# Gated-DeltaNet half-layer: decay matrix, key and query lengths, masking, and the DRAM round trip of the block inverse rescheduled across engines

A Trainium2 kernel in Tile, reviewed for correctness before it was run.

## The reference

~~~python
import math
import jax
import jax.numpy as jnp
from jax import lax
import numpy as np
D_MODEL = 1024
BATCH = 1
SEQ = 256
DEPTH = 4
N_MIXERS = 3
MOBA_HEADS = 8
MOBA_HEAD_DIM = D_MODEL // MOBA_HEADS
MOBA_BLOCK = 256
MOBA_TOPK = 3
MOBA_Q_BLOCK = 64
SCONV_WIDTH = 3
GDN_HEADS = 8
GDN_HEAD_DIM = D_MODEL // GDN_HEADS
GDN_CONV_WIDTH = 4
GDN_CHUNK = 64
FFN_DIM = 2816
FFN_CONV_WIDTH = 3
NORM_EPS = 1e-6
NEG_INF = -1e30
N_MOBA = (DEPTH + 2) // 3
N_SCONV = (DEPTH + 1) // 3
N_GDN = DEPTH // 3
kernel_name = 'hybrid_moba_shortconv_gdn_convffn'
def rmsnorm(x, g):
    xf = x.astype(jnp.float32)
    y = xf * lax.rsqrt(jnp.mean(xf * xf, axis=-1, keepdims=True) + NORM_EPS)
    return (y * g.astype(jnp.float32)).astype(x.dtype)
def l2norm(x):
    return x * lax.rsqrt(jnp.sum(x * x, axis=-1, keepdims=True) + NORM_EPS)
def causal_dwconv(x, w):
    width = w.shape[0]
    seq = x.shape[1]
    xp = jnp.pad(x, ((0, 0), (width - 1, 0), (0, 0)))
    out = w[width - 1] * x
    for k in range(width - 1):
        out = out + w[k] * xp[:, k:k + seq]
    return out
def alibi_slopes(n_heads):
    return jnp.exp2(-8.0 * jnp.arange(1, n_heads + 1, dtype=jnp.float32) / n_heads)
def moba_attention(h, w_qkv, w_o):
    bsz, seq, _ = h.shape
    nh, hd, blk, qb = MOBA_HEADS, MOBA_HEAD_DIM, MOBA_BLOCK, MOBA_Q_BLOCK
    qkv = (h @ w_qkv).reshape(bsz, seq, 3, nh, hd)
    q, k, v = [jnp.swapaxes(qkv[:, :, i], 1, 2) for i in range(3)]
    n_blk = -(-seq // blk)
    pad = n_blk * blk - seq
    k_blocks = jnp.pad(k, ((0, 0), (0, 0), (0, pad), (0, 0))).reshape(bsz, nh, n_blk, blk, hd)
    v_blocks = jnp.pad(v, ((0, 0), (0, 0), (0, pad), (0, 0))).reshape(bsz, nh, n_blk, blk, hd)
    k_mean = jnp.mean(k_blocks.astype(jnp.float32), axis=3)
    n_top = min(MOBA_TOPK, n_blk)
    slopes = alibi_slopes(nh)
    scale = hd ** -0.5
    n_qb = seq // qb
    q_chunks = jnp.moveaxis(q.reshape(bsz, nh, n_qb, qb, hd), 2, 0)
    b_idx = jnp.arange(bsz)[:, None, None, None]
    h_idx = jnp.arange(nh)[None, :, None, None]
    blk_ids = jnp.arange(n_blk)
    offs = jnp.arange(blk)
    def attend(args):
        c, qc = args
        pos_q = c * qb + jnp.arange(qb)
        own = (c * qb) // blk
        gate = jnp.einsum('bhqd,bhnd->bhqn', qc.astype(jnp.float32), k_mean)
        gate = jnp.where(blk_ids < own, gate, NEG_INF)
        _, sel = lax.top_k(gate, n_top)
        sel_ok = jnp.arange(n_top) < own
        k_sel = k_blocks[b_idx, h_idx, sel]
        v_sel = v_blocks[b_idx, h_idx, sel]
        k_own = lax.dynamic_index_in_dim(k_blocks, own, axis=2, keepdims=False)
        v_own = lax.dynamic_index_in_dim(v_blocks, own, axis=2, keepdims=False)
        s_sel = jnp.einsum('bhqd,bhqjkd->bhqjk', qc, k_sel).astype(jnp.float32) * scale
        dist_sel = (pos_q[:, None, None] - (sel[..., None] * blk + offs)).astype(jnp.float32)
        s_sel = s_sel - slopes[:, None, None, None] * dist_sel
        s_sel = jnp.where(sel_ok[:, None], s_sel, NEG_INF)
        dist_own = pos_q[:, None] - (own * blk + offs)[None, :]
        s_own = jnp.einsum('bhqd,bhkd->bhqk', qc, k_own).astype(jnp.float32) * scale
        s_own = s_own - slopes[:, None, None] * dist_own.astype(jnp.float32)
        s_own = jnp.where(dist_own >= 0, s_own, NEG_INF)
        scores = jnp.concatenate([s_sel.reshape(bsz, nh, qb, n_top * blk), s_own], axis=-1)
        p = jax.nn.softmax(scores, axis=-1).astype(v.dtype)
        p_sel = p[..., :n_top * blk].reshape(bsz, nh, qb, n_top, blk)
        p_own = p[..., n_top * blk:]
        return (jnp.einsum('bhqjk,bhqjkd->bhqd', p_sel, v_sel)
                + jnp.einsum('bhqk,bhkd->bhqd', p_own, v_own))
    o = lax.map(attend, (jnp.arange(n_qb), q_chunks))
    o = jnp.moveaxis(o, 0, 2).reshape(bsz, nh, seq, hd)
    o = jnp.swapaxes(o, 1, 2).reshape(bsz, seq, nh * hd)
    return o @ w_o
def short_conv_mixer(h, w_in, conv_w, w_out):
    d = D_MODEL
    proj = h @ w_in
    b_gate, c_gate, xv = proj[..., :d], proj[..., d:2 * d], proj[..., 2 * d:]
    return (b_gate * causal_dwconv(c_gate * xv, conv_w)) @ w_out
def gated_deltanet(h, w_in, conv_w, a_log, dt_bias, norm_w, w_o):
    bsz, seq, _ = h.shape
    nh, dh, cs = GDN_HEADS, GDN_HEAD_DIM, GDN_CHUNK
    d = nh * dh
    f32 = jnp.float32
    proj = h @ w_in
    qkv = jax.nn.silu(causal_dwconv(proj[..., :3 * d], conv_w))
    z = proj[..., 3 * d:4 * d].reshape(bsz, seq, nh, dh).astype(f32)
    b_logit = proj[..., 4 * d:4 * d + nh].astype(f32)
    a_in = proj[..., 4 * d + nh:].astype(f32)
    q, k, v = [qkv[..., i * d:(i + 1) * d].reshape(bsz, seq, nh, dh).astype(f32) for i in range(3)]
    q = l2norm(q) * (dh ** -0.5)
    k = l2norm(k)
    beta = jax.nn.sigmoid(b_logit)
    g = -jnp.exp(a_log.astype(f32)) * jax.nn.softplus(a_in + dt_bias.astype(f32))
    n_ch = seq // cs
    def chunks(t):
        t = jnp.moveaxis(t, 2, 1)
        return t.reshape((bsz, nh, n_ch, cs) + t.shape[3:])
    q, k, v, beta, g = chunks(q), chunks(k), chunks(v), chunks(beta), chunks(g)
    gc = jnp.cumsum(g, axis=-1)
    idx = jnp.arange(cs)
    incl = idx[:, None] >= idx[None, :]
    strict = idx[:, None] > idx[None, :]
    diff = gc[..., :, None] - gc[..., None, :]
    decay = jnp.where(incl, jnp.exp(jnp.where(incl, diff, 0.0)), 0.0)
    k_beta = k * beta[..., None]
    v_beta = v * beta[..., None]
    a_mat = jnp.where(strict, jnp.einsum('bhnid,bhnjd->bhnij', k_beta, k) * decay, 0.0)
    eye = jnp.eye(cs, dtype=f32)
    t_mat = lax.linalg.triangular_solve(a_mat + eye, jnp.broadcast_to(eye, a_mat.shape),
                                        left_side=True, lower=True, unit_diagonal=True)
    u = t_mat @ v_beta
    w = t_mat @ (k_beta * jnp.exp(gc)[..., None])
    attn = jnp.where(incl, jnp.einsum('bhnid,bhnjd->bhnij', q, k) * decay, 0.0)
    q_dec = q * jnp.exp(gc)[..., None]
    g_last = gc[..., -1]
    k_dec = k * jnp.exp(g_last[..., None] - gc)[..., None]
    state_decay = jnp.exp(g_last)
    def step(state, inp):
        q_i, k_i, u_i, w_i, a_i, sd_i = inp
        v_new = u_i - w_i @ state
        o_i = q_i @ state + a_i @ v_new
        state = state * sd_i[..., None, None] + jnp.einsum('bhck,bhcv->bhkv', k_i, v_new)
        return state, o_i
    xs = (jnp.moveaxis(q_dec, 2, 0), jnp.moveaxis(k_dec, 2, 0), jnp.moveaxis(u, 2, 0),
          jnp.moveaxis(w, 2, 0), jnp.moveaxis(attn, 2, 0), jnp.moveaxis(state_decay, 2, 0))
    state0 = jnp.zeros((bsz, nh, dh, dh), f32)
    _, o = lax.scan(step, state0, xs)
    o = jnp.moveaxis(o, 0, 2).reshape(bsz, nh, seq, dh)
    o = jnp.swapaxes(o, 1, 2)
    o = o * lax.rsqrt(jnp.mean(o * o, axis=-1, keepdims=True) + NORM_EPS) * norm_w.astype(f32)
    o = o * jax.nn.silu(z)
    return o.reshape(bsz, seq, d).astype(h.dtype) @ w_o
def conv_ffn(h, w_up, conv_w, w_down):
    u = causal_dwconv(h @ w_up, conv_w)
    gate, up = u[..., :FFN_DIM], u[..., FFN_DIM:]
    return (jax.nn.silu(gate) * up) @ w_down
def setup_inputs(seed: int = 0) -> dict:
    key = jax.random.key(seed)
    ks = jax.random.split(key, 24)
    f32 = jnp.float32
    d = D_MODEL
    def dense(k, shape):
        return jax.random.normal(k, shape, f32) * (shape[-2] ** -0.5)
    def gain(k, shape):
        return 1.0 + 0.02 * jax.random.normal(k, shape, f32)
    def conv(k, shape):
        return jax.random.normal(k, shape, f32) * (shape[-2] ** -0.5)
    dt = jnp.exp(jax.random.uniform(ks[14], (N_GDN, GDN_HEADS), f32, math.log(1e-3), math.log(1e-1)))
    return {
        'x': jax.random.normal(ks[0], (BATCH, SEQ, d), f32),
        'mix_norm': gain(ks[1], (DEPTH, d)),
        'ffn_norm': gain(ks[2], (DEPTH, d)),
        'final_norm': gain(ks[3], (d,)),
        'moba_w_qkv': dense(ks[4], (N_MOBA, d, 3 * d)),
        'moba_w_o': dense(ks[5], (N_MOBA, d, d)),
        'sconv_w_in': dense(ks[6], (N_SCONV, d, 3 * d)),
        'sconv_conv': conv(ks[7], (N_SCONV, SCONV_WIDTH, d)),
        'sconv_w_out': dense(ks[8], (N_SCONV, d, d)),
        'gdn_w_in': dense(ks[9], (N_GDN, d, 4 * d + 2 * GDN_HEADS)),
        'gdn_conv': conv(ks[10], (N_GDN, GDN_CONV_WIDTH, 3 * d)),
        'gdn_a_log': jnp.log(jax.random.uniform(ks[11], (N_GDN, GDN_HEADS), f32, 1.0, 16.0)),
        'gdn_dt_bias': dt + jnp.log(-jnp.expm1(-dt)),
        'gdn_norm': gain(ks[12], (N_GDN, GDN_HEAD_DIM)),
        'gdn_w_o': dense(ks[13], (N_GDN, d, d)),
        'ffn_w_up': dense(ks[15], (DEPTH, d, 2 * FFN_DIM)),
        'ffn_conv': conv(ks[16], (DEPTH, FFN_CONV_WIDTH, 2 * FFN_DIM)),
        'ffn_w_down': dense(ks[17], (DEPTH, FFN_DIM, d)),
    }
def reference(x, mix_norm, ffn_norm, final_norm, moba_w_qkv, moba_w_o, sconv_w_in, sconv_conv,
              sconv_w_out, gdn_w_in, gdn_conv, gdn_a_log, gdn_dt_bias, gdn_norm, gdn_w_o,
              ffn_w_up, ffn_conv, ffn_w_down):
    for i in range(DEPTH):
        kind, j = i % N_MIXERS, i // N_MIXERS
        h = rmsnorm(x, mix_norm[i])
        if kind == 0:
            h = moba_attention(h, moba_w_qkv[j], moba_w_o[j])
        elif kind == 1:
            h = short_conv_mixer(h, sconv_w_in[j], sconv_conv[j], sconv_w_out[j])
        else:
            h = gated_deltanet(h, gdn_w_in[j], gdn_conv[j], gdn_a_log[j], gdn_dt_bias[j],
                               gdn_norm[j], gdn_w_o[j])
        x = x + h
        x = x + conv_ffn(rmsnorm(x, ffn_norm[i]), ffn_w_up[i], ffn_conv[i], ffn_w_down[i])
    return rmsnorm(x, final_norm)
_drawn_inputs = setup_inputs
def setup_inputs(seed=0):
    import zlib
    import numpy as np
    out = dict(_drawn_inputs(seed))
    spreads = {}
    factors = {}
    for name, (base, spread) in spreads.items():
        noise = np.random.default_rng([zlib.crc32(name.encode()), seed]).standard_normal(out[name].shape)
        drawn = base * np.exp(spread * noise) if base else spread * noise
        out[name] = jnp.asarray(drawn.astype(out[name].dtype))
    for name, factor in factors.items():
        out[name] = (out[name] * factor).astype(out[name].dtype)
    return out
~~~

## The kernel before

This version passed the check below.

Parts that the change does not touch are left out, as marked.

~~~python
from contextlib import ExitStack
import numpy as np
import concourse.bass as bass
import concourse.tile as tile
from concourse import mybir
from concourse._compat import with_exitstack
F32 = mybir.dt.float32
F32R = mybir.dt.float32r
AF = mybir.ActivationFunctionType
ALU = mybir.AluOpType
PSUM = bass.MemoryType.PSUM
P = 128
D = 1024
T = 256
DEPTH = 4
KB = D // P
H = 8
FFN = 2816
FB = FFN // P
EPS = 1e-6
CH = 8
CW = CH * P
N_MOBA, N_SCONV, N_GDN = 2, 1, 1
G_H = 4
BLK = 16
NB = 6
GDN_FILL = "q0 q1 q2 q3 q4 q5 q6 q7 v0 z0 v1 v2 v3 z1 z2 z3"
PRIO = (1, 0)
WARM = 5
OUT = [slice(0, 1), slice(1, 3), slice(3, 5), slice(5, 7), slice(7, 8)]
TILE = 0.327
SCALED = 5
LAG = 1.75
L_HEAD, L_SOFTMAX, L_TURN, L_MIX, L_READY = 3.5, 9.0, 1.0, 2.5, 0.5
L_QK, L_V, L_LEN, L_SYS, L_BLOCKS, L_JOIN, L_XI, L_PM, L_OUT = 6.0, 6.0, 1.0, 0.5, 6.0, 13.0, 1.0, 2.5, 1.0
PV_MIX = 0
PV_FFN = PV_MIX + DEPTH * KB
PV_FIN = PV_FFN + DEPTH * KB
PV_SC = PV_FIN + KB
PV_GC = PV_SC + 3 * KB
PV_FC = PV_GC + 4 * 3 * KB
PV_GN = PV_FC + DEPTH * 3 * 2 * FB
PV_N = PV_GN + 1
C_ID = 0
C_ONE = C_ID + P
C_BASE = C_ONE + P
C_TRI = C_BASE + 3 * P
C_NEG = C_TRI + P
C_BD = C_NEG + P
C_LV = C_BD + P
C_UP = C_LV + P
C_EO = C_UP + P
C_ST = C_EO + 2
C_N = C_ST + 2 * H
def constants():
    i = np.arange(P)
    c = np.zeros((P, C_N), np.float32)
    c[:, C_ID:C_ID + P] = np.eye(P)
    c[:, C_ONE:C_ONE + P] = 1.0
    dist0 = i[:, None] - i[None, :]
    dist1 = P + i[:, None] - np.arange(2 * P)[None, :]
    base = np.concatenate([dist0, dist1], 1).astype(np.float32)
    c[:, C_BASE:C_BASE + 3 * P] = np.where(base >= 0, base, 1e33)
    c[:, C_TRI:C_TRI + P] = i[:, None] <= i[None, :]
    c[:, C_NEG:C_NEG + P] = np.where(i[None, :] >= i[:, None], 0.0, -1e30)
    c[:, C_ST:C_ST + 2 * H] = i[:, None] % (2 * H) == np.arange(2 * H)[None, :]
    b = i // BLK
    c[:, C_BD:C_BD + P] = b[:, None] // 2 == b[None, :] // 2
    lower = (b[:, None] == b[None, :] + 1) & (b[:, None] % 2 == 1)
    c[:, C_LV:C_LV + P] = np.where(lower, -1.0, 0.0)
    c[:, C_UP:C_UP + P] = lower.T
    c[:, C_EO:C_EO + 2] = b[:, None] % 2 == np.arange(2)[None, :]
    return c
def plan(n_k, *cuts):
    return [(g, ks) for groups, cut in cuts for ks in (range(cut), range(cut, n_k)) for g in groups if ks]
PAIRS = [(n, n + 1) for n in range(0, KB, 2)]
PLAN_ALL = plan(KB, (PAIRS, KB))
PLAN_HALVES = plan(KB, (PAIRS, KB // 2))
PLAN_DOWN = plan(FB, (PAIRS[:2], FB - 5), (PAIRS[2:3], FB), ([(KB - 2,), (KB - 1,)], FB))
QK_GROUPS = [(0, 1)] + [(h,) for h in range(2, H)]
class Stream:
    RAW, AHEAD, FINE = 4, 5, 4
# ... lines 83 to 91 left out
    def load_piece(self):
        c = self.loaded
        if c < self.n:
            if self.piece == 0:
                self.raw[c] = self.pool.tile([P, CW], F32, name="wraw", bufs=self.RAW)
            s = self.pieces(c)[self.piece]
            self.nc.sync.dma_start(out=self.raw[c][:, s], in_=self.dram[c][:, s])
            self.piece += 1
            if self.piece == len(self.pieces(c)):
                self.loaded, self.piece = c + 1, 0
                if c >= 8 and self.later:
                    out, src = self.later.pop(0)
                    self.nc.sync.dma_start(out=out, in_=src)
    def load(self):
        c = self.loaded
        while self.loaded == c and c < self.n:
            self.load_piece()
    def convert(self):
        c = self.split
        if c < self.n:
# ... lines 112 to 114 left out
            hi = self.pool.tile([P, CW], F32R, name="whi", bufs=self.AHEAD + 1)
            lo = self.pool.tile([P, CW], F32R, name="wlo", bufs=self.AHEAD + 1)
            for s in self.pieces(c):
                self.nc.scalar.copy(hi[:, s], raw[:, s])
                self.nc.vector.tensor_sub(lo[:, s], raw[:, s], hi[:, s].bitcast(F32))
            self.parts[c] = (hi, lo)
            self.split += 1
            self.load()
    def take(self, n=1):
        c, o = divmod(self.at, CH)
        if o == 0:
            self.parts.pop(c - 1, None)
            while self.split < min(self.n, c + self.AHEAD):
                self.convert()
# ... lines 129 to 132 left out
class Weave:
    def __init__(self):
        self.t, self.done, self.steps = 0.0, {}, []
    def set(self, name, lag=0.0):
        self.done[name] = self.t + lag
    def add(self, step):
        self.steps.append([self.t, step])
    def due(self, at):
        return max((self.done.get(n, 1e9) for n in at), default=self.t) if isinstance(at, tuple) else at
    def pump(self):
        while True:
            step = next((s for s in self.steps if self.due(s[0]) <= self.t), None)
            if step is None:
                return
            try:
# ... lines 148 to 168 left out
def trunk(ctx: ExitStack, tc: tile.TileContext, xT, wstream, pvec, cst, wba, hv, out):
    nc = tc.nc
    V, S, G = nc.vector, nc.scalar, nc.gpsimd
    keep = ctx.enter_context(tc.tile_pool(name="keep", bufs=1))
    wpool = ctx.enter_context(tc.tile_pool(name="wpool", bufs=1))
    psum = ctx.enter_context(tc.tile_pool(name="psum", bufs=1, space=PSUM))
    tmp = ctx.enter_context(tc.tile_pool(name="tmp", bufs=2))
    x = keep.tile([P, KB, T], F32, name="x")
    xht = keep.tile([P, KB, T], F32R, name="xh")
    xlt = keep.tile([P, KB, T], F32R, name="xl")
    xh, xl = [[z[:, k, :] for k in range(KB)] for z in (xht, xlt)]
    pv = keep.tile([P, PV_N], F32, name="pv")
    cs = keep.tile([P, C_N], F32, name="cs")
    xg = []
    half8 = keep.tile([P, 2, 8], F32, name="half8")
    V.memset(half8[:, 0], -0.5)
    V.memset(half8[:, 1], 0.5)
    warm = keep.tile([P, 8], F32, name="warm")
# ... lines 187 to 200 left out
    PE = Tensor()
    idle = keep.tile([P, T], F32, name="idle")
    V.memset(idle, 0.0)
    for _ in range(WARM):
        PE.matmul(psum.tile([P, 512], F32, name="sm", bufs=4)[:, :T], lhsT=idle[:, :P], rhs=idle,
                  start=True, stop=True)
    def after(inst):
        tc.add_manual_dep(inst.ins, PE.last.ins.name, mybir.DependencyInfo(
# ... lines 209 to 212 left out
    def bank(tag, bufs=4):
        return psum.tile([P, 512], F32, name=tag, bufs=bufs)
# ... lines 215 to 227 left out
    def squares(n, apart=KB):
        if n == 0:
            sums.clear()
        sq = tmp.tile([P, T], F32, name="sq", bufs=5)
# ... lines 232 to 238 left out
    class Norm:
        def steps(self, copy=True):
# ... lines 241 to 249 left out
            ms = tmp.tile([P, 2], F32, name="ms")
            V.tensor_scalar(ms, ps[:, 0:2], 1.0 / D, EPS, op0=ALU.mult, op1=ALU.add)
            self.rt = tmp.tile([P, 2], F32, name="rt")
# ... lines 253 to 259 left out
            if copy:
                self.rb = tmp.tile([P, T], F32, name="rb")
# ... lines 262 to 290 left out
    def pairs(z):
        return z.rearrange("p (g t) -> p g t", g=2)
    def residual(n_k, rh, rl, gain, order, needs=None):
        pss = {}
        for blocks, ks in order:
# ... lines 296 to 328 left out
    def ffn(l, gain):
        base = PV_FC + l * 3 * 2 * FB
        nm = Norm()
        with tc.tile_pool(name=f"ffn{l}", bufs=1) as pool:
            aw = pool.tile([P, FB, 2, T], F32R, name="aw")
            xs = pool.tile([P, KB, 2, T], F32R, name="xs")
            def scaled():
                yield 0, ("norm",)
                for k in range(KB):
                    t = pool.tile([P, T], F32, name="t", bufs=2)
# ... lines 339 to 343 left out
            def gate(j, pss):
                yield 0, ("norm",)
                u = pool.tile([P, 2, T], F32, name="u", bufs=2)
# ... lines 347 to 352 left out
                y = pool.tile([P, 2, T], F32, name="y", bufs=2)
# ... lines 354 to 357 left out
                a = pool.tile([P, T], F32, name="a", bufs=2)
# ... lines 359 to 375 left out
    def moba(gain):
        scale = P ** -0.5
        nm = Norm()
        with tc.tile_pool(name="moba", bufs=1) as pool:
            rq = pool.tile([P, 2, T], F32, name="rq")
            pT = pool.tile([P, H, 3, P], F32, name="pT")
            v = pool.tile([P, 2, D], F32, name="v")
            oh = pool.tile([P, H, T], F32R, name="oh")
            ol = pool.tile([P, H, T], F32R, name="ol")
            rows = (slice(0, P), slice(P, 3 * P))
            def head(h, ps):
# ... lines 387 to 390 left out
                qk = pool.tile([P, 2, T], F32, name="qk", bufs=2)
                V.tensor_mul(qk, pairs(ps), rq)
                nb = pool.tile([P, 3 * P], F32, name="nb", bufs=2)
# ... lines 394 to 398 left out
                p = pool.tile([P, 3 * P], F32, name="p", bufs=2)
                st = pool.tile([P, 6], F32, name="st", bufs=2)
# ... lines 401 to 415 left out
            def mix(half, pss):
# ... lines 417 to 419 left out
                for h in range(4 * half, 4 * half + 4):
                    yield 0, (f"p{h}",)
                    po = bank("sm")
                    hs = slice(h * P, (h + 1) * P)
                    PE.matmul(po[:, :T], lhsT=v[:, 0, hs], rhs=pT[:, h, 0:2, :], start=True, stop=False)
# ... lines 425 to 428 left out
            def fill():
# ... lines 430 to 432 left out
                for hs in QK_GROUPS:
                    pss = [bank("mm") for _ in hs]
                    yield from products(pss, range(KB), KB, xh, xl)
                    if hs[0] == 0:
                        wv.add(nm.steps())
                    for h, ps in zip(hs, pss):
                        wv.add(head(h, ps))
                for half in range(2):
                    pss = [bank("mm") for _ in range(2)]
                    for k in range(KB):
# ... lines 443 to 448 left out
                        yield 4 * TILE
                    wv.add(mix(half, pss))
                yield from residual(H, [oh[:, h, :] for h in range(H)], [ol[:, h, :] for h in range(H)], gain,
                                    PLAN_HALVES, {0: ("o0",), KB // 2: ("o1",)})
            wv.run(fill())
    def sconv(gain):
        nm = Norm()
        with tc.tile_pool(name="sconv", bufs=1) as pool:
            r2 = pool.tile([P, T], F32, name="r2")
            yw = pool.tile([P, KB, 2, T], F32R, name="yw")
            def gate(j, pcx, pb):
# ... lines 460 to 462 left out
                c = pool.tile([P, T], F32, name="c", bufs=2)
                V.tensor_mul(c, pcx[:, :T], r2)
                V.tensor_mul(c, c, pcx[:, T:])
                y = pool.tile([P, T], F32, name="y", bufs=2)
# ... lines 467 to 470 left out
            def fill():
                for j in range(KB):
                    pcx, pb = bank("mm"), bank("mm")
                    yield from products([pcx], range(KB), KB, xh, xl)
                    if j == 0:
                        wv.add(nm.steps())
                    yield from product(pb[:, :T], KB, xh, xl)
                    wv.add(gate(j, pcx, pb))
                yield from residual_wide(KB, [side_by_side(yw[:, j]) for j in range(KB)], gain, PLAN_ALL)
            wv.run(fill())
    def gdn(gain):
        nm = Norm()
        NS = 2 * G_H
        with tc.tile_pool(name="gdn", bufs=1) as pool, \
                tc.tile_pool(name="gdn_dram", bufs=2, space=bass.MemoryType.DRAM) as dram:
            wb = pool.tile([P, KB, 2 * H], F32, name="wb")
            hp = pool.tile([P, 2 * H], F32, name="hp")
            nc.sync.dma_start(out=wb, in_=wba)
            nc.sync.dma_start(out=hp, in_=hv)
            ws2 = pool.tile([P, KB, 4 * H], F32R, name="ws2")
            S.copy(ws2[:, :, :2 * H], wb)
            V.tensor_sub(ws2[:, :, 2 * H:], wb, ws2[:, :, :2 * H].bitcast(F32))
            bt = pool.tile([P, 2, H], F32, name="bt")
            g = pool.tile([P, 2, H], F32, name="g")
            gc = pool.tile([P, 3, H], F32, name="gc")
            dl = pool.tile([P, H], F32, name="dl")
            eg = pool.tile([P, H], F32, name="eg")
            neg = pool.tile([P, H], F32, name="neg")
            yh, yl = {}, {}
            def big(dt=F32):
                return pool.tile([P, NS, P], dt, name="big", bufs=NB)
            def taps(q, h):
                return [PV_GC + k * 3 * KB + q * KB + h for k in (3, 2, 1, 0)]
            def gates():
                e = pool.tile([P, 2, H], F32, name="e")
                ea = pool.tile([P, H], F32, name="ea")
                pg = bank("sm")
                for k in range(KB):
                    PE.matmul(pg[:4 * H, :T], lhsT=ws2[:, k, :], rhs=xh[k], start=(k == 0), stop=False)
                    PE.matmul(pg[:4 * H, :T], lhsT=ws2[:, k, :], rhs=xl[k], start=False, stop=(k == KB - 1))
                yield 1.75, ("norm",)
                gs = pool.tile([4 * H, T], F32, name="gs")
                S.copy(gs, pg[:4 * H, :T])
                yield 0, LAG
                pba = bank("sm")
                for t in range(2):
                    PE.matmul(pba[:, t * 16:(t + 1) * 16], lhsT=gs[:, t * P:(t + 1) * P],
                              rhs=cs[:4 * H, C_ST:C_ST + 2 * H], start=True, stop=True)
                for t in range(2):
                    V.tensor_scalar(bt[:, t, :], pba[:, t * 16:t * 16 + H], nm.rt[:, t:t + 1], None, op0=ALU.mult)
                    V.scalar_tensor_tensor(g[:, t, :], pba[:, t * 16 + H:t * 16 + 16], nm.rt[:, t:t + 1], hp[:, H:],
                                           op0=ALU.mult, op1=ALU.add)
                yield 0.1, 0
                S.activation(bt, bt, AF.Exp, scale=-1.0)
                S.activation(e, g, AF.Abs)
                S.activation(e, e, AF.Exp, scale=-1.0)
                S.activation(ea, hp[:, :H], AF.Exp)
                S.activation(e, e, AF.Ln, bias=1.0)
                V.tensor_scalar(bt, bt, 1.0, None, op0=ALU.add)
                V.reciprocal(bt, bt)
                V.scalar_tensor_tensor(g, g, 0.0, e, op0=ALU.max, op1=ALU.add)
                V.scalar_tensor_tensor(g, g, -1.0, ea.unsqueeze(1).to_broadcast([P, 2, H]),
                                       op0=ALU.mult, op1=ALU.mult)
                yield 0, 5 * LAG
                pg = bank("sm")
                PE.matmul(pg[:, 0:2 * H], lhsT=tri, rhs=g.rearrange("p a b -> p (a b)"), start=True, stop=False,
                          skip_group_check=True)
                PE.matmul(pg[:, 2 * H:3 * H], lhsT=ones, rhs=g[:, 0, :], start=False, stop=True,
                          skip_group_check=True)
                V.tensor_copy(gc.rearrange("p a b -> p (a b)"), pg[:, :3 * H])
                V.tensor_sub(dl, gc[:, 2, :], gc[:, 0, :])
                S.activation(dl, dl, AF.Exp)
                S.activation(eg, gc[:, 1, :], AF.Exp)
                V.tensor_scalar(neg, eg, -1.0, None, op0=ALU.mult)
                wv.set("gates")
                yield 0.1, LAG
                for s in halves:
                    yield from decays(s)
            class Half:
                def __init__(self, h0):
                    self.h0, self.y = h0, []
            def decays(s):
                s.dt = big().rearrange("p (a t) i -> p a t i", t=2)
                for a2 in range(0, G_H, 2):
                    pd = bank("sm")
                    for q in range(4):
                        h, t = s.h0 + a2 + q // 2, q % 2
                        PE.matmul(pd[:, q * P:(q + 1) * P], lhsT=g[:, t, h:h + 1].to_broadcast([P, P]),
                                  rhs=tri, start=True, stop=True)
                    for q in range(4):
                        a, t = a2 + q // 2, q % 2
                        V.scalar_tensor_tensor(s.dt[:, a, t, :], pd[:, q * P:(q + 1) * P],
                                               gc[:, t, s.h0 + a:s.h0 + a + 1], cs[:, C_NEG:C_NEG + P],
                                               op0=ALU.subtract, op1=ALU.add)
                    yield 0.9, 0
                S.activation(s.dt, s.dt, AF.Exp)
                wv.set(f"d{s.h0}")
            def queries_keys(h, ps):
                yield 0, ("norm",)
                u = pool.tile([P, 2, T], F32, name="u", bufs=4)
                V.tensor_mul(u, pairs(ps), nm.rb2)
                y = pool.tile([P, 2, T], F32, name="yqk", bufs=H)
                for q in range(2):
                    conv(y[:, q, :], u[:, q, :], taps(q, h))
                yield 0, (f"d{G_H}",)
                S.activation(y, y, AF.Silu)
                halves[h // G_H].y.append(y)
                wv.set(f"q{h}", L_QK)
            def lengths(s):
                s.kt = pool.tile([P, G_H, P], F32, name="kt", bufs=2)
                s.rn = pool.tile([P, 2, NS], F32, name="rn", bufs=2)
                sj = pool.tile([P, 2, NS], F32, name="sj", bufs=2)
                sw = pool.tile([P, G_H], F32, name="sw", bufs=2)
                sm = pool.tile([P, 2, NS], F32, name="sums", bufs=2)
                for a in range(G_H):
                    yield 0, (f"q{s.h0 + a}",)
                    pt = bank("sm")
                    for i in range(4):
                        q, t = divmod(i, 2)
                        PE.transpose(pt[:, i * P:(i + 1) * P], s.y[a][:, q, t * P:(t + 1) * P], ident)
                    S.copy(s.kt[:, a, :], pt[:, 2 * P:3 * P])
                    for i in range(4):
                        q, t = divmod(i, 2)
                        m = 2 * a + t
                        jk = pool.tile([P, P], F32, name="jk", bufs=1)
                        S.activation(jk, pt[:, i * P:(i + 1) * P], AF.Square, accum_out=sm[:, q, m:m + 1])
                    yield 0.22, L_LEN
                yield 0, ("gates",)
                V.tensor_scalar(sj[:, 0, :], sm[:, 0, :], EPS, float(P), op0=ALU.add, op1=ALU.mult)
                V.tensor_scalar(sj[:, 1, :], sm[:, 1, :], EPS, None, op0=ALU.add)
                for q in (1, 0):
                    G.tensor_tensor(s.rn[:, q, :], sj[:, q, :], half8[:, q, :], op=ALU.pow)
                s.sk = pool.tile([P, NS], F32, name="sk", bufs=2)
                V.reciprocal(s.sk, sj[:, 1, :])
                sk = s.sk.rearrange("p (a t) -> p t a", t=2)
                V.tensor_mul(sk, sk, bt[:, :, s.h0:s.h0 + G_H])
                V.tensor_mul(sw, sk[:, 0, :], dl[:, s.h0:s.h0 + G_H])
                V.tensor_mul(s.kt, s.kt, sw.unsqueeze(2).to_broadcast([P, G_H, P]))
                wv.set(f"l{s.h0}")
            def systems(s):
                s.aq = pool.tile([P, NS, 2, P], F32, name="aq", bufs=2)
                yield 0, (f"d{s.h0}",)
                for a in range(G_H):
                    y = s.y[a]
                    pk = bank("sm")
                    for t in range(2):
                        ts = slice(t * P, (t + 1) * P)
                        PE.matmul(pk[:, t * T:(t + 1) * T], lhsT=y[:, 1, ts], rhs=y[:, 0:2, ts],
                                  start=True, stop=True)
                    for t in range(2):
                        m = 2 * a + t
                        V.scalar_tensor_tensor(s.aq[:, m], pk[:, t * T:(t + 1) * T].rearrange(
                            "p (q i) -> p q i", q=2), s.sk[:, m:m + 1],
                            s.dt[:, a, t, :].unsqueeze(1).to_broadcast([P, 2, P]), op0=ALU.mult, op1=ALU.mult)
                    yield 0.87, 0.5 * LAG
                nb = P // BLK
                row = (BLK * P + BLK) * nb
                d1 = dram.tile([NS * row], F32, name="d1")
                nc.sync.dma_start(
                    out=d1.rearrange("(m x) -> m x", m=NS)[:, :P * P].rearrange("m (p c) -> p m c", p=P),
                    in_=s.aq[:, :, 1, :])
                s.d1 = d1
                s.am = big()
                V.tensor_mul(s.am, s.aq[:, :, 1, :],
                             cs[:, C_UP:C_UP + P].unsqueeze(1).to_broadcast([P, NS, P]))
            def invert(s):
                nb, d1 = P // BLK, s.d1
                bl = pool.tile([NS * nb, BLK, BLK], F32, name="bl", bufs=1)
                with nc.allow_non_contiguous_dma(reason="16 values of a block's row"):
                    nc.sync.dma_start(
                        out=bl, in_=d1.rearrange("(q y) -> q y", q=NS * nb)[:, :BLK * P]
                        .rearrange("q (j c) -> q j c", j=BLK)[:, :, :BLK])
                xb = pool.tile([NS * nb, BLK, BLK], F32, name="xb", bufs=1)
                xm = pool.tile([NS * nb, BLK, BLK], F32, name="xm", bufs=1)
                G.memset(xb, 0.0)
                G.memset(xb.rearrange("p j i -> p (j i)")[:, ::BLK + 1], 1.0)
                yield 0, L_BLOCKS
                G.tensor_scalar(xb[:, 0, 1:], bl[:, 0, 1:], -1.0, None, op0=ALU.mult)
                for k in range(1, BLK - 1):
                    n, r = k + 1, BLK - 1 - k
                    G.tensor_mul(xm[:, :n, :r], xb[:, :n, k:k + 1].to_broadcast([NS * nb, n, r]),
                                 bl[:, k:k + 1, k + 1:].to_broadcast([NS * nb, n, r]))
                    G.tensor_sub(xb[:, :n, k + 1:], xb[:, :n, k + 1:], xm[:, :n, :r])
                d2 = dram.tile([NS, nb, BLK, BLK], F32, name="d2")
                nc.sync.dma_start(out=d2.rearrange("m b j i -> (m b) j i"), in_=xb)
                xc = pool.tile([P, NS, BLK], F32, name="xc", bufs=1)
                with nc.allow_non_contiguous_dma(reason="16 values of a block's row"):
                    nc.sync.dma_start(out=xc, in_=d2.rearrange("m b j i -> (b j) m i"))
                s.xt32 = pool.tile([P, NS, 2, BLK], F32, name="xt32", bufs=2)
                yield 0, L_JOIN
                after(V.tensor_mul(s.xt32, xc.unsqueeze(2).to_broadcast([P, NS, 2, BLK]),
                                   cs[:, C_EO:C_EO + 2].unsqueeze(1).unsqueeze(3).to_broadcast([P, NS, 2, BLK])))
            def turn(s):
                s.xi32 = pool.tile([P, NS, 2 * BLK], F32, name="xi32", bufs=2)
                V.transpose(s.xi32.rearrange("p m i -> p (m i)"), s.xt32.rearrange("p m e i -> p (m e i)"))
            def join16(s):
                nb = P // BLK
                turn(s)
                yield 0, L_XI
                pp = bank("sm")
                for m in range(NS):
                    PE.matmul(pp[:, m * BLK:(m + 1) * BLK], lhsT=s.am[:, m, :], rhs=s.xi32[:, m, :BLK],
                              start=True, stop=True)
                pm = big()
                V.tensor_mul(pm.rearrange("p m (b i) -> p m b i", b=nb),
                             pp[:, :NS * BLK].rearrange("p (m i) -> p m i", m=NS).unsqueeze(2)
                             .to_broadcast([P, NS, nb, BLK]),
                             cs[:, C_LV:C_LV + P].rearrange("p (b i) -> p b i", b=nb).unsqueeze(1)
                             .to_broadcast([P, NS, nb, BLK]))
                yield 0.8, L_PM
                pzt = bank("sm")
                for m in range(NS):
                    PE.matmul(pzt[:, m * BLK:(m + 1) * BLK], lhsT=pm[:, m, :], rhs=s.xt32[:, m, 1, :],
# ... lines 684 to 686 left out
                turn(s)
                yield 0.8, L_XI
                s.xt, s.xi = big(), pool.tile([P // 2, NS, P // 2], F32, name="xi", bufs=2)
                x32 = s.xt32.rearrange("p m e i -> p m (e i)")
                V.tensor_mul(s.xt.rearrange("p m (b i) -> p m b i", b=4),
                             x32.unsqueeze(2).to_broadcast([P, NS, 4, 2 * BLK]),
                             cs[:, C_BD:C_BD + P].rearrange("p (b i) -> p b i", b=4).unsqueeze(1)
                             .to_broadcast([P, NS, 4, 2 * BLK]))
                G.memset(s.xi, 0.0)
                for b in range(0, P // 2, 2 * BLK):
                    up = slice(b, b + 2 * BLK)
                    S.copy(s.xi[up, :, up], s.xi32[up])
            def join_half(s, n, starts, lower, xi, xt):
                pp, pzt = bank("sm"), bank("sm")
                cols = lambda z, m: z[:, m * n:(m + 1) * n]
                wide = lambda z: z.rearrange("p (m i) -> p m i", m=NS)
                for b in starts:
                    up, dn = slice(b, b + n), slice(b + n, b + 2 * n)
                    for m in range(NS):
                        PE.matmul(cols(pp[dn], m), lhsT=s.aq[up, m, 1, dn], rhs=xi(up, m), start=True, stop=True)
                pm = pool.tile([P, NS, n], F32, name="m4", bufs=6)
                for b in starts:
# ... lines 709 to 711 left out
                for b in starts:
                    up, dn = slice(b, b + n), slice(b + n, b + 2 * n)
                    for m in range(NS):
                        PE.matmul(cols(pzt[up], m), lhsT=pm[dn, m, :], rhs=xt(dn, m), start=True, stop=True)
                    S.copy(s.xt[up, :, dn], wide(pzt[up, :NS * n]))
                    if b in lower:
                        pz = bank("sm")
                        for m in range(NS):
                            PE.matmul(cols(pz[dn], m), lhsT=xt(dn, m), rhs=pm[dn, m, :], start=True, stop=True)
                        S.copy(s.xi[dn, :, up], wide(pz[dn, :NS * n]))
                yield 0.7 * (len(starts) + len(lower)) * n / 32, LAG
            def values(h, ps):
                s, a = halves[h // G_H], h % G_H
                yield 0, ("norm",)
                if a == 0:
                    s.r = big().rearrange("p (t a) i -> p t a i", t=2)
                u = pool.tile([P, 2, T], F32, name="u", bufs=4)
                V.tensor_mul(u, pairs(ps), nm.rb2)
                y = pool.tile([P, 2, T], F32, name="u", bufs=4)
                for q in range(2):
                    conv(y[:, q, :], u[:, q, :], taps(2, h + q))
                S.activation(y, y, AF.Silu)
                yield 0, L_V
                yield 0, (f"l{s.h0}",)
                pt = bank("sm")
                for i in range(4):
                    q, t = divmod(i, 2)
                    PE.transpose(pt[:, i * P:(i + 1) * P], y[:, q, t * P:(t + 1) * P], ident)
                for i in range(4):
                    q, t = divmod(i, 2)
                    m = 2 * (a + q) + t
                    S.activation(s.r[:, t, a + q, :], pt[:, i * P:(i + 1) * P], AF.Copy,
                                 scale=s.rn[:, 1, m:m + 1])
                wv.set(f"v{h}", LAG)
                yield 0.22, 0
            def solve(s, t):
                pw = bank("sm")
                for a in range(G_H):
                    PE.matmul(pw[:, a * P:(a + 1) * P], lhsT=s.xt[:, 2 * a + t, :], rhs=s.r[:, t, a, :],
                              start=True, stop=True)
                w = pool.tile([P, G_H, P], F32, name="m4", bufs=6)
                S.copy(w.rearrange("p a i -> p (a i)"), pw)
                return w
            def scores(s, t, w):
                po = bank("sm")
                for a in range(G_H):
                    PE.matmul(po[:, a * P:(a + 1) * P], lhsT=s.aq[:, 2 * a + t, 0, :], rhs=w[:, a, :],
                              start=True, stop=True)
                return po
            def finish(s, t, o):
                if t == 0:
                    s.og = big().rearrange("p (a t) i -> p a t i", t=2)
                jk = pool.tile([P, P], F32, name="jk", bufs=1)
                f = pool.tile([P, 2, G_H], F32, name="f", bufs=2)
                for a in range(G_H):
                    m = 2 * a + t
                    S.activation(jk, o[:, a, :], AF.Square, scale=s.rn[:, 0, m:m + 1],
                                 accum_out=f[:, 0, a:a + 1])
                V.tensor_scalar(f[:, 0, :], f[:, 0, :], 1.0 / P, EPS, op0=ALU.mult, op1=ALU.add)
                G.tensor_tensor(f[:, 1, :], f[:, 0, :], half8[:, 0, :G_H], op=ALU.pow)
                V.tensor_mul(f[:, 1, :], f[:, 1, :], s.rn[:, 0, :].rearrange("p (a t) -> p t a", t=2)[:, t, :])
                on = pool.tile([P, G_H, P], F32, name="m4", bufs=6)
                V.tensor_mul(on, o, f[:, 1, :].unsqueeze(2).to_broadcast([P, G_H, P]))
                yield 0, 2 * LAG
                pt = bank("sm")
                for a in range(G_H):
                    PE.transpose(pt[:, a * P:(a + 1) * P], on[:, a, :], ident)
                S.copy(s.og[:, :, t, :], pt.rearrange("p (a i) -> p a i", a=G_H))
                if t == 1:
                    wv.set(f"f{s.h0}")
                yield 0.22, 0
            def half(s):
                yield from lengths(s)
                yield 0, L_SYS
                yield from systems(s)
                yield from invert(s)
                yield from join16(s)
                yield from join_half(s, 32, (0, 64), (0,), lambda r, m: s.xi32[r, m, :],
                                     lambda r, m: s.xt32[r, m].rearrange("p e i -> p (e i)"))
                yield from join_half(s, 64, (0,), (), lambda r, m: s.xi[:, m, :], lambda r, m: s.xt[r, m, r])
                yield 0, (f"v{s.h0}", f"v{s.h0 + 2}")
                w = solve(s, 0)
                yield 0.87, LAG
                pst = bank("sm")
                for a in range(G_H):
                    PE.matmul(pst[:, a * P:(a + 1) * P], lhsT=s.kt[:, a, :], rhs=w[:, a, :], start=True, stop=True)
                st = pool.tile([P, G_H, P], F32, name="m4", bufs=6)
                S.copy(st.rearrange("p a i -> p (a i)"), pst)
                po = scores(s, 0, w)
                yield 1.74, LAG / 2
                wv.add(finish(s, 0, po.rearrange("p (a i) -> p a i", a=G_H)))
                ps = bank("sm")
                for a in range(G_H):
                    PE.matmul(ps[:, a * P:(a + 1) * P], lhsT=s.y[a][:, 1, P:], rhs=st[:, a, :],
                              start=True, stop=True)
                for a in range(G_H):
                    h = s.h0 + a
                    V.scalar_tensor_tensor(s.r[:, 1, a, :], ps[:, a * P:(a + 1) * P], neg[:, h:h + 1],
                                           s.r[:, 1, a, :], op0=ALU.mult, op1=ALU.add)
                pq = bank("sm")
                for a in range(G_H):
                    PE.matmul(pq[:, a * P:(a + 1) * P], lhsT=s.y[a][:, 0, P:], rhs=st[:, a, :],
                              start=True, stop=True)
                qs = pool.tile([P, G_H, P], F32, name="m4", bufs=6)
                V.tensor_mul(qs, pq.rearrange("p (a i) -> p a i", a=G_H),
                             eg[:, s.h0:s.h0 + G_H].unsqueeze(2).to_broadcast([P, G_H, P]))
                yield 1.74, LAG
                w = solve(s, 1)
# ... lines 820 to 823 left out
                yield from finish(s, 1, qs)
                for h in range(s.h0, s.h0 + G_H, 2):
                    yield 0, (f"z{h}", f"f{s.h0}")
                    output(h)
                wv.set(f"o{s.h0 // G_H}", L_OUT)
            zs = {}
            def gate(h, ps):
                yield 0, ("norm",)
                z = zs[h] = pool.tile([P, 2, T], F32, name="z", bufs=4)
# ... lines 833 to 835 left out
            def output(h):
                n, a = divmod(h, G_H)
                if a == 0:
                    yh[n], yl[n] = [big(F32R).rearrange("p (a t) i -> p a (t i)", t=2) for _ in range(2)]
                    for b in range(G_H):
                        yhs[h + b], yls[h + b] = yh[n][:, b, :], yl[n][:, b, :]
                z = zs.pop(h)
                o2 = halves[n].og[:, a:a + 2].rearrange("p a t i -> p a (t i)")
                V.scalar_tensor_tensor(z, o2, col(PV_GN), z, op0=ALU.mult, op1=ALU.mult)
                split(yh[n][:, a:a + 2, :], yl[n][:, a:a + 2, :], z)
            halves = [Half(0), Half(G_H)]
            yhs, yls = {}, {}
            def fill():
# ... lines 849 to 851 left out
                for job in GDN_FILL.split():
                    ps = bank("mm")
                    yield from products([ps], range(KB), KB, xh, xl)
                    if job == "q0":
                        wv.add(nm.steps())
                        wv.add(gates())
                        for n in PRIO:
                            wv.add(half(halves[n]))
                    n = int(job[1:])
                    wv.add({"q": queries_keys, "v": values, "z": gate}[job[0]](n if job[0] == "q" else 2 * n, ps))
                yield from residual(KB, yhs, yls, gain, PLAN_HALVES, {0: ("o0",), KB // 2: ("o1",)})
            wv.run(fill())
# ... lines 864 to 866 left out
    for l in range(DEPTH):
        kind = l % 3
        subs.append((lambda g, l=l, kind=kind: moba(g) if kind == 0 else sconv(g) if kind == 1
                     else gdn(g), PV_FFN + l * KB))
        subs.append((lambda g, l=l: ffn(l, g), PV_MIX + (l + 1) * KB if l + 1 < DEPTH else None))
    for f, g in subs:
        if g is None:
            fin = ctx.enter_context(tc.tile_pool(name="fin", bufs=1))
            xg.append(fin.tile([P, KB, T], F32, name="xg"))
# ... lines 876 to 938 left out
def kernel(**inputs):
# ... lines 940 to 943 left out
    args = [nc.dram_tensor(n, v.shape, mybir.dt.from_np(v.dtype), kind="ExternalInput").ap()
            for n, v in arrays.items()]
    args.append(nc.dram_tensor("out", (P, KB, T), F32, kind="ExternalOutput").ap())
# ... lines 947 to 952 left out
~~~

## The change

The change shortens the critical chain of the gated-delta layer. The decay matrix becomes `exp(-|gc_i - gc_j|)`, formed on ScalarE without a mask constant, and the causal mask of the query scores is applied later with `tri`. Squared lengths come from one `Square` per head and four one-column matmuls instead of four transposes with accumulating activations. The block-inverse DMAs move to the scalar queue, and they, the `am` mask and the `kt` scaling are placed later by new lags and `after` edges.

~~~diff
--- before.py
+++ after.py
@@ -31,9 +31,10 @@
 TILE = 0.327
 SCALED = 5
 LAG = 1.75
 L_HEAD, L_SOFTMAX, L_TURN, L_MIX, L_READY = 3.5, 9.0, 1.0, 2.5, 0.5
-L_QK, L_V, L_LEN, L_SYS, L_BLOCKS, L_JOIN, L_XI, L_PM, L_OUT = 6.0, 6.0, 1.0, 0.5, 6.0, 13.0, 1.0, 2.5, 1.0
+L_QK, L_V, L_LEN, L_SYS, L_XI, L_PM, L_OUT = 7.5, 6.0, 1.0, 0.5, 2.0, 2.5, 1.0
+L_STORE, L_BLOCKS, L_ROWS, L_BACK, L_MASK, L_JOIN = 1.0, 5.0, 9.0, 1.5, 1.0, 4.5
 PV_MIX = 0
 PV_FFN = PV_MIX + DEPTH * KB
 PV_FIN = PV_FFN + DEPTH * KB
 PV_SC = PV_FIN + KB
@@ -44,10 +45,9 @@
 C_ID = 0
 C_ONE = C_ID + P
 C_BASE = C_ONE + P
 C_TRI = C_BASE + 3 * P
-C_NEG = C_TRI + P
-C_BD = C_NEG + P
+C_BD = C_TRI + P
 C_LV = C_BD + P
 C_UP = C_LV + P
 C_EO = C_UP + P
 C_ST = C_EO + 2
@@ -61,9 +61,8 @@
     dist1 = P + i[:, None] - np.arange(2 * P)[None, :]
     base = np.concatenate([dist0, dist1], 1).astype(np.float32)
     c[:, C_BASE:C_BASE + 3 * P] = np.where(base >= 0, base, 1e33)
     c[:, C_TRI:C_TRI + P] = i[:, None] <= i[None, :]
-    c[:, C_NEG:C_NEG + P] = np.where(i[None, :] >= i[:, None], 0.0, -1e30)
     c[:, C_ST:C_ST + 2 * H] = i[:, None] % (2 * H) == np.arange(2 * H)[None, :]
     b = i // BLK
     c[:, C_BD:C_BD + P] = b[:, None] // 2 == b[None, :] // 2
     lower = (b[:, None] == b[None, :] + 1) & (b[:, None] % 2 == 1)
@@ -495,8 +494,9 @@
             gc = pool.tile([P, 3, H], F32, name="gc")
             dl = pool.tile([P, H], F32, name="dl")
             eg = pool.tile([P, H], F32, name="eg")
             neg = pool.tile([P, H], F32, name="neg")
+            ngc = pool.tile([P, 2, H], F32, name="ngc")
             yh, yl = {}, {}
             def big(dt=F32):
                 return pool.tile([P, NS, P], dt, name="big", bufs=NB)
             def taps(q, h):
@@ -537,8 +537,9 @@
                           skip_group_check=True)
                 PE.matmul(pg[:, 2 * H:3 * H], lhsT=ones, rhs=g[:, 0, :], start=False, stop=True,
                           skip_group_check=True)
                 V.tensor_copy(gc.rearrange("p a b -> p (a b)"), pg[:, :3 * H])
+                V.tensor_scalar(ngc, gc[:, :2], -1.0, None, op0=ALU.mult)
                 V.tensor_sub(dl, gc[:, 2, :], gc[:, 0, :])
                 S.activation(dl, dl, AF.Exp)
                 S.activation(eg, gc[:, 1, :], AF.Exp)
                 V.tensor_scalar(neg, eg, -1.0, None, op0=ALU.mult)
@@ -547,9 +548,9 @@
                 for s in halves:
                     yield from decays(s)
             class Half:
                 def __init__(self, h0):
-                    self.h0, self.y = h0, []
+                    self.h0, self.y, self.sq = h0, [], []
             def decays(s):
                 s.dt = big().rearrange("p (a t) i -> p a t i", t=2)
                 for a2 in range(0, G_H, 2):
                     pd = bank("sm")
@@ -558,13 +559,12 @@
                         PE.matmul(pd[:, q * P:(q + 1) * P], lhsT=g[:, t, h:h + 1].to_broadcast([P, P]),
                                   rhs=tri, start=True, stop=True)
                     for q in range(4):
                         a, t = a2 + q // 2, q % 2
-                        V.scalar_tensor_tensor(s.dt[:, a, t, :], pd[:, q * P:(q + 1) * P],
-                                               gc[:, t, s.h0 + a:s.h0 + a + 1], cs[:, C_NEG:C_NEG + P],
-                                               op0=ALU.subtract, op1=ALU.add)
+                        S.activation(s.dt[:, a, t, :], pd[:, q * P:(q + 1) * P], AF.Abs,
+                                     bias=ngc[:, t, s.h0 + a:s.h0 + a + 1])
                     yield 0.9, 0
-                S.activation(s.dt, s.dt, AF.Exp)
+                S.activation(s.dt, s.dt, AF.Exp, scale=-1.0)
                 wv.set(f"d{s.h0}")
             def queries_keys(h, ps):
                 yield 0, ("norm",)
                 u = pool.tile([P, 2, T], F32, name="u", bufs=4)
@@ -574,8 +574,11 @@
                     conv(y[:, q, :], u[:, q, :], taps(q, h))
                 yield 0, (f"d{G_H}",)
                 S.activation(y, y, AF.Silu)
                 halves[h // G_H].y.append(y)
+                sq = pool.tile([P, 2, T], F32, name="m4", bufs=6)
+                S.activation(sq, y, AF.Square)
+                halves[h // G_H].sq.append(sq)
                 wv.set(f"q{h}", L_QK)
             def lengths(s):
                 s.kt = pool.tile([P, G_H, P], F32, name="kt", bufs=2)
                 s.rn = pool.tile([P, 2, NS], F32, name="rn", bufs=2)
@@ -584,18 +587,16 @@
                 sm = pool.tile([P, 2, NS], F32, name="sums", bufs=2)
                 for a in range(G_H):
                     yield 0, (f"q{s.h0 + a}",)
                     pt = bank("sm")
+                    PE.transpose(pt[:, :P], s.y[a][:, 1, :P], ident)
                     for i in range(4):
                         q, t = divmod(i, 2)
-                        PE.transpose(pt[:, i * P:(i + 1) * P], s.y[a][:, q, t * P:(t + 1) * P], ident)
-                    S.copy(s.kt[:, a, :], pt[:, 2 * P:3 * P])
-                    for i in range(4):
-                        q, t = divmod(i, 2)
-                        m = 2 * a + t
-                        jk = pool.tile([P, P], F32, name="jk", bufs=1)
-                        S.activation(jk, pt[:, i * P:(i + 1) * P], AF.Square, accum_out=sm[:, q, m:m + 1])
-                    yield 0.22, L_LEN
+                        PE.matmul(pt[:, P + i:P + i + 1], lhsT=s.sq[a][:, q, t * P:(t + 1) * P], rhs=ones[:, 0:1],
+                                  start=True, stop=True)
+                    S.copy(s.kt[:, a, :], pt[:, :P])
+                    S.copy(sm[:, :, 2 * a:2 * a + 2], pt[:, P:P + 4].rearrange("p (q t) -> p q t", q=2))
+                    yield 0.4, L_LEN
                 yield 0, ("gates",)
                 V.tensor_scalar(sj[:, 0, :], sm[:, 0, :], EPS, float(P), op0=ALU.add, op1=ALU.mult)
                 V.tensor_scalar(sj[:, 1, :], sm[:, 1, :], EPS, None, op0=ALU.add)
                 for q in (1, 0):
@@ -604,9 +605,9 @@
                 V.reciprocal(s.sk, sj[:, 1, :])
                 sk = s.sk.rearrange("p (a t) -> p t a", t=2)
                 V.tensor_mul(sk, sk, bt[:, :, s.h0:s.h0 + G_H])
                 V.tensor_mul(sw, sk[:, 0, :], dl[:, s.h0:s.h0 + G_H])
-                V.tensor_mul(s.kt, s.kt, sw.unsqueeze(2).to_broadcast([P, G_H, P]))
+                s.sw = sw
                 wv.set(f"l{s.h0}")
             def systems(s):
                 s.aq = pool.tile([P, NS, 2, P], F32, name="aq", bufs=2)
                 yield 0, (f"d{s.h0}",)
@@ -622,23 +623,21 @@
                         V.scalar_tensor_tensor(s.aq[:, m], pk[:, t * T:(t + 1) * T].rearrange(
                             "p (q i) -> p q i", q=2), s.sk[:, m:m + 1],
                             s.dt[:, a, t, :].unsqueeze(1).to_broadcast([P, 2, P]), op0=ALU.mult, op1=ALU.mult)
                     yield 0.87, 0.5 * LAG
+                yield 0, L_STORE
                 nb = P // BLK
                 row = (BLK * P + BLK) * nb
                 d1 = dram.tile([NS * row], F32, name="d1")
-                nc.sync.dma_start(
+                after(nc.scalar.dma_start(
                     out=d1.rearrange("(m x) -> m x", m=NS)[:, :P * P].rearrange("m (p c) -> p m c", p=P),
-                    in_=s.aq[:, :, 1, :])
+                    in_=s.aq[:, :, 1, :]))
                 s.d1 = d1
-                s.am = big()
-                V.tensor_mul(s.am, s.aq[:, :, 1, :],
-                             cs[:, C_UP:C_UP + P].unsqueeze(1).to_broadcast([P, NS, P]))
             def invert(s):
                 nb, d1 = P // BLK, s.d1
                 bl = pool.tile([NS * nb, BLK, BLK], F32, name="bl", bufs=1)
                 with nc.allow_non_contiguous_dma(reason="16 values of a block's row"):
-                    nc.sync.dma_start(
+                    nc.scalar.dma_start(
                         out=bl, in_=d1.rearrange("(q y) -> q y", q=NS * nb)[:, :BLK * P]
                         .rearrange("q (j c) -> q j c", j=BLK)[:, :, :BLK])
                 xb = pool.tile([NS * nb, BLK, BLK], F32, name="xb", bufs=1)
                 xm = pool.tile([NS * nb, BLK, BLK], F32, name="xm", bufs=1)
@@ -651,12 +650,18 @@
                     G.tensor_mul(xm[:, :n, :r], xb[:, :n, k:k + 1].to_broadcast([NS * nb, n, r]),
                                  bl[:, k:k + 1, k + 1:].to_broadcast([NS * nb, n, r]))
                     G.tensor_sub(xb[:, :n, k + 1:], xb[:, :n, k + 1:], xm[:, :n, :r])
                 d2 = dram.tile([NS, nb, BLK, BLK], F32, name="d2")
-                nc.sync.dma_start(out=d2.rearrange("m b j i -> (m b) j i"), in_=xb)
+                yield 0, L_ROWS
+                after(nc.scalar.dma_start(out=d2.rearrange("m b j i -> (m b) j i"), in_=xb))
+                yield 0, L_BACK
                 xc = pool.tile([P, NS, BLK], F32, name="xc", bufs=1)
                 with nc.allow_non_contiguous_dma(reason="16 values of a block's row"):
-                    nc.sync.dma_start(out=xc, in_=d2.rearrange("m b j i -> (b j) m i"))
+                    after(nc.scalar.dma_start(out=xc, in_=d2.rearrange("m b j i -> (b j) m i")))
+                yield 0, L_MASK
+                s.am = big()
+                after(V.tensor_mul(s.am, s.aq[:, :, 1, :],
+                                   cs[:, C_UP:C_UP + P].unsqueeze(1).to_broadcast([P, NS, P])))
                 s.xt32 = pool.tile([P, NS, 2, BLK], F32, name="xt32", bufs=2)
                 yield 0, L_JOIN
                 after(V.tensor_mul(s.xt32, xc.unsqueeze(2).to_broadcast([P, NS, 2, BLK]),
                                    cs[:, C_EO:C_EO + 2].unsqueeze(1).unsqueeze(3).to_broadcast([P, NS, 2, BLK])))
@@ -785,8 +790,10 @@
                 yield 0, L_SYS
                 yield from systems(s)
                 yield from invert(s)
                 yield from join16(s)
+                after(V.tensor_mul(s.kt, s.kt, s.sw.unsqueeze(2).to_broadcast([P, G_H, P])))
+                after(V.tensor_mul(s.aq[:, :, 0, :], s.aq[:, :, 0, :], tri.unsqueeze(1).to_broadcast([P, NS, P])))
                 yield from join_half(s, 32, (0, 64), (0,), lambda r, m: s.xi32[r, m, :],
                                      lambda r, m: s.xt32[r, m].rearrange("p e i -> p (e i)"))
                 yield from join_half(s, 64, (0,), (), lambda r, m: s.xi[:, m, :], lambda r, m: s.xt[r, m, r])
                 yield 0, (f"v{s.h0}", f"v{s.h0 + 2}")
~~~

## The check

The check is the build for the chip, then a run in the instruction-level simulator with its race detector on. The run must end, and the outputs must be finite and agree with the reference within bounds. The ways it can end:

A. it passes
B. a data race: two accesses to the same memory (SBUF, PSUM or DRAM) that nothing orders, a PSUM bank conflict among them
C. a semaphore race: a wait that different increments can meet, or an increment or clear that is not ordered with a wait and can change what the wait sees
D. deadlock or hang: instructions wait on each other for ever, whether the build finds the cycle, the simulator stops, or the run times out
E. NaN or inf turns up in an output or on the way
F. wrong values: finite, but they differ from the reference by more than the check allows
G. a read of memory that was never written or still holds another tile's data, or an access out of bounds
H. the build refuses the kernel: no space, an operand or instruction that the hardware rules do not allow, or a check of the builder such as low-precision accumulation
I. the chip stops the program with an error

## The review, before the run

**Unmasked decay.** `g` ends as `-exp(a_log) * softplus`, so `gc` falls monotonically. For i >= j, `-|gc_i - gc_j|` is therefore the old exponent. For i < j it is finite and at most 0, so `exp` stays within 1 and cannot overflow. `ngc` is written from `gc[:, :2]` before `decays` runs, and its `[P,1]` slice is a legal bias.

What was zero in `s.aq` is now non-zero, so every reader matters:
- `invert` reads only `bl[:, 0, 1:]` and `bl[:, k:k+1, k+1:]`, which is strict upper.
- `s.am` is multiplied by `C_UP`.
- `join_half` reads `s.aq[up, m, 1, dn]`, whose columns all lie beyond its rows.
- `scores` reads plane 0, which is multiplied by `tri` after `join16` and before the first `scores`. `tri[j,i]` is j <= i, the inclusive mask in this [key, query] layout.

`s.dt` has no other reader.

**Lengths.** The transpose fills `pt[:, :P]` with the t=0 key, formerly column block 2. The matmuls fill columns P..P+3 with i = 2q+t, and the copy to `sm[:, :, 2a:2a+2]` splits them as (q t). All four columns are written on 128 partitions. Each matmul is a closed start/stop group. The Trainium skill's PSUM page says that a first matmul clears bits, not data, so the transposed block survives.

**kt scaling.** It moves from `lengths` to after `join16`. The only reader is `pst`, which is later. `sw` has two slots for two halves.

**Tag `m4`, 6 slots, now with 8 `sq` tiles.** Sizes match: 2×256 = 4×128 = 512 floats. Both half generators run, so `sq0`..`sq3` are released by half 0's own `lengths`. With about 5.2 us per job and `d4` near 25 us, about four heads pile up and about two more arrive within `L_QK` = 7.5. That gives five or six live. A seventh would wait only on one-column matmuls that need no `m4` tile, so there is no cycle.

**Tag `big`, 6 slots.** `am` is born later than before, usually after both `dt` tiles are gone. The tight points are r0, r1, xt0, xt1, og0, og1 = 6, then each yh/yl pair replacing that half's r and xt. This is unchanged or looser.

**One-slot tags `bl`, `xb`, `xm`, `xc`.** This is the place that deserves the least trust. The new yields in `invert` let the halves interleave. `xc` of the second half waits for `xt32` of the first. If the halves swapped order between `xc` and `xt32`, the order of first writes in the `xt32` tag would close a cycle. A swap needs both halves due in one pump, with half 1 listed first.

Half 1 waits for q7, so it trails half 0 by about 20 us. The first half's `xt32` comes only 5.5 us after its `xc`. Likewise `xb` goes to the d2 store about 14 us after its memset. The order holds.

**`after` edges.** Each points to a PE instruction already emitted. No PE instruction emitted before the first half's d2 store depends on the second half's `xb`, whose first PE use is in its own `join16`, so these edges close no loop.

**DMAs on the scalar queue.** Shapes are unchanged. d1 and d2 are pool tiles, so store-to-load order is tracked as before. The last `bl` element of a system is 7·2064 + 15·128 + 15 = 16383, inside the written 16384. The later write to `aq` plane 0 does not touch plane 1, which the store reads.

**Space.** `cs` loses 128 columns (512 bytes a partition) and `ngc` adds 16 values. No shown line still uses `C_NEG`. A left-out use, or `dma_start` returning something without `.ins`, would stop the build. Neither looks likely.

**Numerics.** `pd` and `gc` may round differently. With `gc` of order 100 that is about 1e-5 absolute in the exponent. The sums of squares stay fp32.

A 0.85, B 0.02, C 0.01, D 0.05, E 0.01, F 0.02, G 0.01, H 0.03, I 0.00

Forecast: A.

## The result

The version passed the check. It also gave the right result on a Trainium2 chip.

## Which parts matter

Each of these was run through the same check:

- the change without its part at lines 626 to 635 (from `nb = P // BLK`) of the kernel before: passed the check

## Why

**Unmasked decay.** The unwanted half of the old exponent was masked by `C_NEG`. The new one is `AF.Abs` with `bias=ngc[...]`, followed by `S.activation(s.dt, s.dt, AF.Exp, scale=-1.0)`.

`g` is minus a product of positives, so `gc` never rises. For i >= j the value equals the old one up to rounding. For i < j it is at most 1. Because the unwanted half stays finite, it can be removed later by a multiply. With the plain difference and no `Abs`, `exp` in that half could overflow, and `tri`'s zero would then turn inf into NaN (not run).

**Readers of the unwanted half.**
- `invert` reads only `bl[:, 0, 1:]` and `bl[:, k:k+1, k+1:]`, both strictly above the diagonal.
- `s.am` is masked by `C_UP`.
- `join_half` reads `s.aq[up, m, 1, dn]`, where every column lies past every row.
- `scores` reads plane 0. `half` multiplies that plane by `tri` after `join16`, before the first call of `scores`.

Without the `tri` line, later keys would leak into earlier queries and give finite wrong values (not run).

**Lengths.** Index i = 2q + t selects both the `s.sq[a]` slice and the column `P + i`. The copy reads the columns as `(q t)` into `sm[:, :, 2 * a:2 * a + 2]`. A swapped order would mix up the chunks or the query and key lengths (not run).

The transpose and the four one-column matmuls share a bank. Each is a closed group, and the Trainium skill's PSUM page says that a starting matmul clears status bits and leaves the data. The first 128 columns therefore survive.

**Delayed scaling of `kt`.** The multiply by `s.sw` stands in `half` before `lhsT=s.kt[:, a, :]`, the only matmul shown that reads `kt`. `sw` has two slots and there are two halves, so neither half's `sw` waits for the other's slot.

**Slots.** `m4` keeps six slots and now also serves eight `sq` tiles of 512 floats, the size of its largest old users. `lengths` releases an `sq` without taking an `m4` tile itself, so a `Square` that waits on slots held by `sq` tiles has a release that takes no `m4` slot. The number live at once is an estimate from the lags.

For `big`, the run without lines 626 to 635 is informative. Read as a plain reversal, it restores the early `s.am = big()` while the later one in `invert` stays. It also passed, so the six slots bore an extra tile per half, though one that no shown line reads and that is needed only for its own multiply.

**One-slot tiles in `invert`.** In code order one half writes `xc`, then writes `xt32` from it. The other half's `xc` must wait for that `xt32`. By the lags the halves keep their order: half 1 needs q7, whose projection comes about four jobs of 16 × 0.327 after that of q3, while `xc` to `xt32` takes only `L_MASK + L_JOIN` = 5.5. A lag difference large enough to swap them could have closed a cycle (not run).

**DRAM round trip.** `d1` and `d2` are pool tiles, so each load waits for its store by tracked dependency and not by sharing a queue. The last `d1` element read in a system is 16383, and 16384 are written.

With that part left out, the `d1` store goes back to the sync queue without `L_STORE` or `after`, and the check still passes. That part is thus not needed for correctness.

**Not settled.** No run isolates the `tri` multiply, the `Abs`, the `m4` sharing or the other queue moves. The exact slot occupancy and the class of edge that `after` adds are not visible.

## On a chip

A simulator pass leaves open the real timing of the DRAM round trip, which the lag constants only estimate. Here the result states that the version was also right on a Trainium2 chip. How many runs or inputs that covers is not shown.

## The review in hindsight

The forecast was right. The deciding step was listing every shown reader of `s.aq` once its lower half stopped being zero, and finding that each one either reads above the diagonal or is masked first. Together with "finite and at most 0", that closes the wrong-value and the NaN routes of the decay change. The bound on the last `bl` element and the (q t) column order were also checked with numbers.

One gap is real. The review treated "DMAs on the scalar queue" as a matter of shapes, bounds, overlap and DRAM order. ScalarE's queue now carries issues that wait on other work: the `d2` store waits for GpSimd's `xb` loop, and the `xc` load waits for that store. Activations that other engines need can stand behind them.

The code answers most of this. The GpSimd loop reads `bl`, `xb` and `xm`, whose writers all come earlier in code order, so that wait points backward. That the one-slot tags and the `after` edges add no cycle rests on the order of the halves and on the pass.

The `m4` figure of "five or six live" is an estimate from lags. The stronger argument, which the review also gave, is that the releasing matmuls take no `m4` tile. The doubt about `xc` and `xt32` was well placed and was answered by an estimate from the lags, with which the pass agrees. The run with lines 626 to 635 left out supports the relaxed view of `big` only weakly, since no shown line reads its extra tile, and does not test that doubt.

## What to carry to other kernels

When a mask is moved later or dropped, list every reader of the unmasked data, and check that the unwanted entries stay finite so that a later multiply by zero can remove them. When a tag gains users, check that whatever releases its tiles does not need a slot of the same tag, unless another of its slots is free or can come free by then. When a DMA moves to another engine's queue, see that its wait points backward in code order, and that a load of what it stores waits for its completion, since a shared queue does not order that load after the store.
